# A change to a kernel

A Trainium2 kernel in Tile. Each change is traced through the code before it is run; then its result is given, and at the end why.

## The inputs

From the reference program:

~~~python
D_MODEL = 2048
BATCH = 1
SEQ = 256
DEPTH = 1
S5_WIDTH = D_MODEL // 4
S5_GROUP = 16
S5_GROUPS = S5_WIDTH // S5_GROUP
S5_STATE = 64
LRU_WIDTH = 3 * D_MODEL // 4
LRU_HEADS = 12
LRU_HEAD_DIM = LRU_WIDTH // LRU_HEADS
CONV_WIDTH = 4
LRU_C = 8.0
IN_COLS = S5_WIDTH + 2 * LRU_WIDTH + 2 * D_MODEL
MOE_GROUPS = 4
EXPERTS_PER_GROUP = 8
N_EXPERTS = MOE_GROUPS * EXPERTS_PER_GROUP
TOP_K = 2
EXPERT_FF = D_MODEL // 8
NORM_EPS = 1e-6
kernel_name = 'hybrid_s5_rglru_hmoe_block'
~~~

The reference program's inputs, by name, type and shape:

~~~text
x: float32 [1, 256, 2048]
norm_mix_w: float32 [1, 2048]
w_in: float32 [1, 2048, 7680]
b_gate: float32 [1, 4096]
s5_lam_re: float32 [1, 32, 64]
s5_lam_im: float32 [1, 32, 64]
s5_log_step: float32 [1, 32]
s5_b_re: float32 [1, 32, 64, 16]
s5_b_im: float32 [1, 32, 64, 16]
s5_c_re: float32 [1, 32, 16, 64]
s5_c_im: float32 [1, 32, 16, 64]
s5_d: float32 [1, 512]
s5_w_glu: float32 [1, 512, 512]
s5_b_glu: float32 [1, 512]
lru_conv_w: float32 [1, 4, 1536]
lru_conv_b: float32 [1, 1536]
lru_w_a: float32 [1, 12, 128, 128]
lru_b_a: float32 [1, 1536]
lru_w_x: float32 [1, 12, 128, 128]
lru_b_x: float32 [1, 1536]
lru_lambda: float32 [1, 1536]
w_proj_s5: float32 [1, 512, 2048]
w_proj_lru: float32 [1, 1536, 2048]
w_out: float32 [1, 2048, 2048]
norm_ffn_w: float32 [1, 2048]
w_router_group: float32 [1, 2048, 4]
b_router_group: float32 [1, 4]
w_router_expert: float32 [1, 2048, 32]
b_router_expert: float32 [1, 32]
w_e_gate: float32 [1, 32, 2048, 256]
w_e_up: float32 [1, 32, 2048, 256]
w_e_down: float32 [1, 32, 256, 2048]
norm_final_w: float32 [2048]
~~~

## The kernel

This version passes the check below. Parts that the changes do not touch are left out, as marked.

~~~python
import math
from contextlib import ExitStack
import concourse.bass as bass
import concourse.tile as tile
from concourse import mybir
from concourse.masks import make_identity
from concourse._compat import with_exitstack
F32 = mybir.dt.float32
F32R = mybir.dt.float32r
BF16 = mybir.dt.bfloat16
I32 = mybir.dt.int32
AF = mybir.ActivationFunctionType
ALU = mybir.AluOpType
AX = mybir.AxisListType
PSUM = bass.MemoryType.PSUM
DRAM = bass.MemoryType.DRAM
P = 128
T = 256
D = 2048
KD = 16
HEADS = 12
EPS = 1e-6
MAGIC = 12582912.0
LN2_HI = 0.693359375
LN2_LO = -2.12194440e-4
TWO_PI = (6.28125, 0.0019350051879882812, 2.0 * math.pi - 6.28125 - 0.0019350051879882812)
# ... lines 27 to 47 left out
):
    nc = tc.nc
    V, A, G, PE = nc.vector, nc.scalar, nc.gpsimd, nc.tensor
    AHEAD = 4000
    const = ctx.enter_context(tc.tile_pool(name="const", bufs=1))
    units = ctx.enter_context(tc.tile_pool(name="units", bufs=1))
    psum = ctx.enter_context(tc.tile_pool(name="psum", bufs=1, space=PSUM))
    dram = ctx.enter_context(tc.tile_pool(name="dram", bufs=1, space=DRAM))
    x1_d = dram.tile([T, D], F32, name="x1_d")
    uid = [0]
    def nm(s):
        uid[0] += 1
        return f"{s}_{uid[0]}"
    def acc_bank():
        return psum.tile([P, 512], F32, tag="acc", bufs=4, name=nm("acc"))
    def mid_bank():
        return psum.tile([P, 512], F32, tag="mid", bufs=2, name=nm("mid"))
    def aux_bank():
        return psum.tile([P, 512], F32, tag="aux", bufs=2, name=nm("aux"))
    ident = const.tile([P, P], F32, name="ident")
    make_identity(nc, ident)
    prm = const.tile([P, C_END], F32, name="prm")
    mhalf = const.tile([P, 2], F32, name="mhalf")
    V.memset(mhalf, -0.5)
    def col(c, i=0):
        return prm[:, c + i:c + i + 1]
    def split(src, n, pool=units, eng=V):
        hi = pool.tile([P, 1024], F32R, tag="whi", bufs=4, name=nm("whi"))
        lo = pool.tile([P, 1024], F32R, tag="wlo", bufs=4, name=nm("wlo"))
        with tc.high_priority(AHEAD):
            A.activation(hi[:, :n], src, AF.Copy)
            eng.tensor_tensor(lo[:, :n], src, hi[:, :n].bitcast(F32), op=ALU.subtract)
        return hi, lo
    def mm3(ps, whi, wlo, ahi, alo, first, last):
        PE.matmul(ps, whi, ahi, start=first, stop=False)
        PE.matmul(ps, whi, alo, start=False, stop=False)
        PE.matmul(ps, wlo, ahi, start=False, stop=last)
    def mm3w(ps, ahi, alo, whi, wlo, first, last):
        PE.matmul(ps, ahi, whi, start=first, stop=False)
        PE.matmul(ps, alo, whi, start=False, stop=False)
        PE.matmul(ps, ahi, wlo, start=False, stop=last)
    def rsqrt_small(pool, v, n, tag, between=None):
        r = pool.tile([P, n], F32, tag=tag, name=nm(tag))
        t = pool.tile([P, n], F32, tag=tag + "t", name=nm(tag))
        G.tensor_tensor(r, v, mhalf[:, :n], op=ALU.pow)
        if between is not None:
            between()
        V.tensor_tensor(t, r, r, op=ALU.mult)
        V.tensor_tensor(t, t, v, op=ALU.mult)
        V.tensor_scalar(t, t, -0.5, 1.5, op0=ALU.mult, op1=ALU.add)
        V.tensor_tensor(r, r, t, op=ALU.mult)
        return r
    mraw = ctx.enter_context(tc.tile_pool(name="mraw", bufs=1, reuse_waits="tile"))
    left = ExitStack()
    right = ExitStack()
    brp = left.enter_context(tc.tile_pool(name="brp", bufs=1, reuse_waits="tile"))
    hp = right.enter_context(tc.tile_pool(name="hp", bufs=1, side="right", reuse_waits="tile"))
    tb_ = right.enter_context(tc.tile_pool(name="tb_", bufs=1, side="right", reuse_waits="tile"))
    br_hi = brp.tile([P, KD, T], F32R, name="br_hi")
    br_lo = brp.tile([P, KD, T], F32R, name="br_lo")
    hT_hi = hp.tile([P, KD, T], F32R, name="hT_hi")
    hT_lo = hp.tile([P, KD, T], F32R, name="hT_lo")
    part = hp.tile([P, KD, T], F32, name="part")
    last_dma = [None]
    def load_unit(src, n):
        raw = mraw.tile([P, 2048], F32, tag="raw", bufs=3, name=nm("raw"))
        with tc.high_priority(AHEAD):
            last_dma[0] = nc.sync.dma_start(raw[:, :n], src).ins
        return raw
    rb = tb_.tile([P, T], F32, name="rb")
    with tc.tile_pool(name="xp", bufs=1, side="right", reuse_waits="tile") as xp:
        ones = xp.tile([P, P], F32, name="ones")
        V.memset(ones, 1.0)
        xt = xp.tile([P, KD, T], F32, name="xt")
        nc.gpsimd.dma_start(prm, prm_d)
        ssp = aux_bank()[:, :T]
        first_raw = mraw.tile([P, 2048], F32, tag="raw", bufs=3, name="raw_first")
# ... lines 125 to 133 left out
        for k4 in range(4):
            ks = slice(4 * k4, 4 * k4 + 4)
            sq = xp.tile([P, 4, T], F32, tag="sq", bufs=2, name=nm("sq"))
# ... lines 137 to 139 left out
        vv = xp.tile([P, T], F32, name="vv")
        t_ = xp.tile([P, T], F32, name="t_")
# ... lines 142 to 144 left out
        V.tensor_tensor(t_, rb, rb, op=ALU.mult)
        V.tensor_tensor(t_, t_, vv, op=ALU.mult)
        V.tensor_scalar(t_, t_, -0.5, 1.5, op0=ALU.mult, op1=ALU.add)
        V.tensor_tensor(rb, rb, t_, op=ALU.mult)
        for k in range(KD):
            xs = xp.tile([P, T], F32, tag="xs", bufs=2, name=nm("xs"))
# ... lines 151 to 155 left out
    wk = wks.enter_context(tc.tile_pool(name="wk", bufs=1, side="right", reuse_waits="tile"))
    half_b = tb_.tile([P, C_LAM - C_BGATE], F32, name="half_b")
    V.tensor_scalar(half_b, prm[:, C_BGATE:C_LAM], 0.5, None, op0=ALU.mult)
    def hcol(c, i=0):
        c = c - C_BGATE
        return half_b[:, c + i:c + i + 1]
    def exp_parts(z, n, tag):
        t = lambda s, dt=F32: wk.tile([P, n], dt, name=nm(tag + s))
        zc, kf, r, q = t("zc"), t("kf"), t("r"), t("q")
        V.tensor_scalar(zc, z, 88.0, -87.0, op0=ALU.min, op1=ALU.max)
        V.tensor_scalar(kf, zc, math.log2(math.e), MAGIC, op0=ALU.mult, op1=ALU.add)
        V.tensor_scalar(kf, kf, MAGIC, None, op0=ALU.subtract)
# ... lines 168 to 173 left out
        V.tensor_scalar(ei, kf, 127.0, None, op0=ALU.add)
        V.tensor_scalar(eo, ei, 23, None, op0=ALU.logical_shift_left)
        return eo.bitcast(F32), q
    zin = wk.tile([P, 28], F32, name="zin")
# ... lines 178 to 181 left out
    ex = wk.tile([P, 28], F32, name="ex")
    V.scalar_tensor_tensor(ex, q0, 1.0, E0, op0=ALU.add, op1=ALU.mult)
    step = ex[:, 0:16]
    ey = ex[:, 16:28]
    lw = wk.tile([P, 12], F32, name="lw")
    lw2 = wk.tile([P, 12], F32, name="lw2")
    sp = wk.tile([P, 12], F32, name="sp")
    V.tensor_scalar(lw, ey, 2.0, None, op0=ALU.add)
    V.reciprocal(lw, lw)
    V.tensor_tensor(lw, lw, ey, op=ALU.mult)
    V.tensor_tensor(lw2, lw, lw, op=ALU.mult)
# ... lines 193 to 195 left out
    V.scalar_tensor_tensor(sp, sp, 2.0, lw, op0=ALU.add, op1=ALU.mult)
    nl = wk.tile([P, 12], F32, name="nl")
    V.tensor_scalar(nl, prm[:, C_LAM:C_LAM + 12], -1.0, 0.0, op0=ALU.mult, op1=ALU.max)
    V.tensor_tensor(sp, sp, nl, op=ALU.add)
    sp2 = tb_.tile([P, 12], F32, name="sp2")
    sp4n = tb_.tile([P, 12], F32, name="sp4n")
    V.tensor_scalar(sp2, sp, 2.0, None, op0=ALU.mult)
    V.tensor_scalar(sp4n, sp, -4.0, None, op0=ALU.mult)
    t16 = lambda s: wk.tile([P, 16], F32, name=nm(s))
    lre, lim = prm[:, C_LRE:C_LRE + 16], prm[:, C_LIM:C_LIM + 16]
    zr, th = t16("zr"), t16("th")
    V.tensor_tensor(zr, lre, step, op=ALU.mult)
    V.tensor_tensor(th, lim, step, op=ALU.mult)
    E1, q1 = exp_parts(zr, 16, "e1")
    rho, rm1 = tb_.tile([P, 16], F32, name="rho"), t16("rm1")
    V.scalar_tensor_tensor(rho, q1, 1.0, E1, op0=ALU.add, op1=ALU.mult)
    V.tensor_tensor(rm1, q1, E1, op=ALU.mult)
# ... lines 213 to 215 left out
    V.tensor_scalar(kt, kt, MAGIC, None, op0=ALU.subtract)
# ... lines 217 to 219 left out
    V.tensor_scalar(hx, hx, 0.5, None, op0=ALU.mult)
    V.tensor_tensor(y2, hx, hx, op=ALU.mult)
# ... lines 222 to 227 left out
    V.scalar_tensor_tensor(sn, sn, 1.0, hx, op0=ALU.add, op1=ALU.mult)
    V.tensor_scalar(cs, cs, 1.0, None, op0=ALU.add)
    omc, nre, nim, den = t16("omc"), t16("nre"), t16("nim"), t16("den")
    cre, cim, ta, tb = t16("cre"), t16("cim"), t16("ta"), t16("tb")
    LOC = 17
    loc_c = tb_.tile([P, 16, LOC], F32, name="loc_c")
    loc_s = tb_.tile([P, 16, LOC], F32, name="loc_s")
    blk_c = tb_.tile([P, 16, LOC], F32, name="blk_c")
    blk_s = tb_.tile([P, 16, LOC], F32, name="blk_s")
    V.tensor_tensor(omc, sn, sn, op=ALU.mult)
    V.tensor_scalar(omc, omc, 2.0, None, op0=ALU.mult)
    V.tensor_scalar(loc_c[:, :, 1], omc, -1.0, 1.0, op0=ALU.mult, op1=ALU.add)
    V.scalar_tensor_tensor(loc_s[:, :, 1], sn, 2.0, cs, op0=ALU.mult, op1=ALU.mult)
    V.tensor_tensor(nre, rho, omc, op=ALU.mult)
    V.tensor_tensor(nre, rm1, nre, op=ALU.subtract)
    V.tensor_tensor(nim, rho, loc_s[:, :, 1], op=ALU.mult)
    V.tensor_tensor(den, lre, lre, op=ALU.mult)
    V.tensor_tensor(ta, lim, lim, op=ALU.mult)
    V.tensor_tensor(den, den, ta, op=ALU.add)
    V.reciprocal(den, den)
    V.tensor_tensor(ta, nre, lre, op=ALU.mult)
    V.tensor_tensor(tb, nim, lim, op=ALU.mult)
    V.tensor_tensor(ta, ta, tb, op=ALU.add)
    V.tensor_tensor(cre, ta, den, op=ALU.mult)
    V.tensor_tensor(ta, nim, lre, op=ALU.mult)
    V.tensor_tensor(tb, nre, lim, op=ALU.mult)
    V.tensor_tensor(ta, ta, tb, op=ALU.subtract)
    V.tensor_tensor(cim, ta, den, op=ALU.mult)
    bt = tb_.tile([P, 4, 2, P], F32, name="bt")
    cp = tb_.tile([P, 16, 2, 32], F32, name="cp")
    if True:
        s5bc = wk.tile([P, 4, 16, 16], F32, name="s5bc")
        nc.gpsimd.dma_start(s5bc, s5bc_d)
        bpad = wk.tile([P, 2, 16, 32], F32, name="bpad")
        G.memset(bpad, 0.0)
        G.memset(cp, 0.0)
        b1 = wk.tile([P, 16, 16], F32, name="b1")
        b2 = wk.tile([P, 16, 16], F32, name="b2")
# ... lines 266 to 276 left out
        for c in range(4):
            ps = aux_bank()
            for ri in range(2):
                PE.transpose(ps[:, ri * P:(ri + 1) * P],
                             bpad[:, ri, 4 * c:4 * c + 4, :].rearrange("p s i -> p (s i)"), ident)
            A.activation(bt[:, c], ps[:, :2 * P].rearrange("p (r n) -> p r n", r=2), AF.Copy)
    pt1 = wk.tile([P, 16, 8], F32, name="pt1")
    pt2 = wk.tile([P, 16, 8], F32, name="pt2")
# ... lines 285 to 306 left out
    V.tensor_tensor(rho16, rho, rho, op=ALU.mult)
    for _ in range(3):
        V.tensor_tensor(rho16, rho16, rho16, op=ALU.mult)
    d_loc = tb_.tile([P, 16, 16], F32, name="d_loc")
    d_blk = tb_.tile([P, 16, 16], F32, name="d_blk")
# ... lines 312 to 317 left out
    mp = mps.enter_context(tc.tile_pool(name="mp", bufs=1, side="right", reuse_waits="tile"))
    def in_unit(u, a_hi=hT_hi, a_lo=hT_lo, raw=None):
        raw = load_unit(w_in[u], 2048) if raw is None else raw
        ps = acc_bank()[:, :T]
        for hf in range(2):
            hi, lo = split(raw[:, hf * 1024:(hf + 1) * 1024], 1024)
            for kk in range(8):
                k = hf * 8 + kk
                cs_ = slice(kk * P, (kk + 1) * P)
                mm3(ps, hi[:, cs_], lo[:, cs_], a_hi[:, k, :], a_lo[:, k, :], k == 0, k == KD - 1)
        return ps
    uT = tb_.tile([P, 4, T], F32, name="uT")
    def s5_chunk(c):
        yps[c] = aux_bank()
        SB = 2
        for sb in range(4 // SB):
            bz = mp.tile([P, 2, SB, T], F32, tag="bz", bufs=2, name=nm("bz"))
            gz = mp.tile([P, 2, SB, T], F32, tag="gz", bufs=2, name=nm("gz"))
            s0 = 4 * c + sb * SB
            for i in range(SB):
                s = s0 + i
                q = s % 4
                rows = slice(32 * q, 32 * q + 32)
                ps = mid_bank()
                for ri in range(2):
                    PE.matmul(ps[:, ri * T:(ri + 1) * T], bt[rows, c, ri, :], uT[rows, c, :], start=True, stop=True,
                              tile_position=(32 * q, 0))
                p3 = ps.rearrange("p (r j t) -> p r j t", r=2, t=16)
                lc = loc_c[:, s, None, 0:16].to_broadcast([P, 16, 16])
                ls = loc_s[:, s, None, 0:16].to_broadcast([P, 16, 16])
                tt = mp.tile([P, 2, T], F32, tag="st", bufs=2, name=nm("st"))
# ... lines 349 to 356 left out
            d3 = mp.tile([P, SB * T], F32, tag="d3", bufs=1, name=nm("d3"))
            A.activation(d3.rearrange("p (s j t) -> p s j t", s=SB, t=16),
                         d_loc[:, s0:s0 + SB, None, :].to_broadcast([P, SB, 16, 16]), AF.Copy)
            bz4 = bz.rearrange("p r s (j t) -> p r s j t", t=16)
            gz4 = gz.rearrange("p r s (j t) -> p r s j t", t=16)
            def scan():
                for ri in range(2):
                    V.tensor_tensor_scan(gz[:, ri].rearrange("p s t -> p (s t)"), d3,
                                         bz[:, ri].rearrange("p s t -> p (s t)"), 0.0, op0=ALU.mult, op1=ALU.add)
            scan()
            w = lambda: mp.tile([P, SB, 16], F32, tag="cw", bufs=8, name=nm("cw"))
# ... lines 368 to 398 left out
            tr = mp.tile([P, SB, T], F32, tag="st", bufs=2, name=nm("so"))
            ti = mp.tile([P, SB, T], F32, tag="st", bufs=2, name=nm("so"))
# ... lines 401 to 406 left out
            for i in range(SB):
                s = s0 + i
                q = s % 4
                for ri in range(2):
                    PE.matmul(yps[c][32 * q:32 * q + 32, :T], cp[:, s, ri, :], bz[:, ri, i, :],
                              start=(ri == 0), stop=(ri == 1), tile_position=(0, 32 * q))
        V.scalar_tensor_tensor(uT[:, c, :], uT[:, c, :], col(C_S5D, c), yps[c][:, :T], op0=ALU.mult, op1=ALU.add)
    yps = {}
    for c in range(4):
        ps = in_unit(c, br_hi, br_lo, first_raw if c == 0 else None)
        with tc.high_priority(AHEAD):
            V.tensor_tensor(uT[:, c, :], ps, rb, op=ALU.mult)
    s5_chunk(0)
    lps_ = ExitStack()
    lp = lps_.enter_context(tc.tile_pool(name="lp", bufs=1, reuse_waits="tile"))
    HB = 3
    def lt(tag, n=T, dt=F32, bufs=1):
        return lp.tile([P, n], dt, tag=tag, bufs=bufs, name=nm(tag))
    def lru_head(h, ps_in, p_):
        wax = lt("wax", 2 * P)
        with tc.high_priority(AHEAD):
            nc.sync.dma_start(wax, w_ax[h])
        whi, wlo = lt("waxh", 2 * P, F32R), lt("waxl", 2 * P, F32R)
        A.activation(whi, wax, AF.Copy)
        V.tensor_tensor(wlo, wax, whi.bitcast(F32), op=ALU.subtract)
        xc = lt("xc", bufs=3)
        with tc.high_priority(AHEAD):
            A.activation(xc, ps_in, AF.Identity, bias=col(C_CONVB, h), scale=col(C_CONVW, 36 + h))
            for k in range(3):
# ... lines 436 to 438 left out
        xh, xl = lt("xh", dt=F32R), lt("xl", dt=F32R)
        A.activation(xh, xc, AF.Copy)
        V.tensor_tensor(xl, xc, xh.bitcast(F32), op=ALU.subtract)
        ps = mid_bank()
        for w in range(2):
            cs_ = slice(w * P, (w + 1) * P)
            mm3(ps[:, w * T:(w + 1) * T], whi[:, cs_], wlo[:, cs_], xh, xl, True, True)
        tr, ti = lt("tr", bufs=3), lt("ti", bufs=4)
        A.activation(tr, ps[:, :T], AF.Tanh, bias=hcol(C_BA, h), scale=0.5)
        A.activation(ti, ps[:, T:], AF.Tanh, bias=hcol(C_BX, h), scale=0.5)
        a_ = lt("a", bufs=4)
        A.activation(p_, tr, AF.Tanh, bias=sp2[:, h:h + 1], scale=sp2[:, h:h + 1])
        A.activation(a_, tr, AF.Exp, bias=sp4n[:, h:h + 1], scale=sp4n[:, h:h + 1])
        V.scalar_tensor_tensor(a_, a_, 1.0, p_, op0=ALU.add, op1=ALU.mult)
        V.scalar_tensor_tensor(a_, a_, -2.0, p_, op0=ALU.add, op1=ALU.mult)
        V.scalar_tensor_tensor(ti, ti, 1.0, xc, op0=ALU.add, op1=ALU.mult)
        return ti, a_
    def lru_tail(h, ti, a_, p_):
        V.scalar_tensor_tensor(p_, a_, 2.0, p_, op0=ALU.add, op1=ALU.mult)
        V.memset(p_[:, 0:1], 0.5)
        A.activation(a_, a_, AF.Copy, bias=1.0)
        V.tensor_tensor(ti, ti, p_, op=ALU.mult)
        V.tensor_tensor_scan(p_, a_, ti, 0.0, op0=ALU.mult, op1=ALU.add)
        V.tensor_tensor(p_, p_, part[:, 4 + h, :], op=ALU.mult)
        A.activation(br_hi[:, 4 + h, :], p_, AF.Copy)
        V.tensor_tensor(br_lo[:, 4 + h, :], p_, br_hi[:, 4 + h, :].bitcast(F32), op=ALU.subtract)
    def gate_lru(d):
        ps = in_unit(44 + d)
        with tc.high_priority(AHEAD):
            A.activation(part[:, d, :], ps, AF.Tanh, bias=hcol(C_BGATE, 16 + d), scale=0.5)
    for b in range(HEADS // HB):
        for i in range(HB):
            h = HB * b + i
            ps = in_unit(16 + h)
            with tc.high_priority(AHEAD):
                A.activation(part[:, 4 + h, :], ps, AF.Gelu_apprx_tanh)
        pb = lt("pb", HB * T, bufs=2).rearrange("p (h t) -> p h t", h=HB)
# ... lines 476 to 480 left out
        A.activation(pb, pb, AF.Sqrt, scale=0.25)
# ... lines 482 to 487 left out
    gsp = gsp_.enter_context(tc.tile_pool(name="gsp", bufs=1, reuse_waits="tile"))
    gs5 = gsp.tile([P, KD, T], F32, name="gs5")
    s5_chunk(2)
    for d in range(HEADS, KD):
        gate_lru(d)
    s5_chunk(3)
    for d in range(KD):
        raw = load_unit(w_plru[d], 1536)
        ps = acc_bank()[:, :T]
        for hf in range(2):
            hi, lo = split(raw[:, hf * 768:(hf + 1) * 768], 768)
            for kk in range(6):
                k = hf * 6 + kk
                cs_ = slice(kk * P, (kk + 1) * P)
                mm3(ps, hi[:, cs_], lo[:, cs_], br_hi[:, 4 + k, :], br_lo[:, 4 + k, :], k == 0, k == HEADS - 1)
        V.scalar_tensor_tensor(part[:, d, :], part[:, d, :], 1.0, ps, op0=ALU.add, op1=ALU.mult)
    for d in range(KD):
        ps = in_unit(28 + d)
        with tc.high_priority(AHEAD):
            A.activation(gs5[:, d, :], ps, AF.Tanh, bias=hcol(C_BGATE, d), scale=0.5)
    y_hi = mp.tile([P, 4, T], F32R, tag="bz", bufs=2, name="y_hi")
    y_lo = mp.tile([P, 4, T], F32R, tag="gz", bufs=2, name="y_lo")
    A.activation(uT, uT, AF.Gelu_apprx_tanh)
    A.activation(y_hi, uT, AF.Copy)
    V.tensor_tensor(y_lo, uT, y_hi.bitcast(F32), op=ALU.subtract)
    raw = load_unit(w_glu, 2048)
    for hf in range(2):
        hi, lo = split(raw[:, hf * 1024:(hf + 1) * 1024], 1024)
        for oo in range(2):
            o = 2 * hf + oo
            ps = acc_bank()[:, :T]
            for k in range(4):
                cs_ = slice((oo * 4 + k) * P, (oo * 4 + k + 1) * P)
                mm3(ps, hi[:, cs_], lo[:, cs_], y_hi[:, k, :], y_lo[:, k, :], k == 0, k == 3)
            tg = mp.tile([P, T], F32, tag="st", bufs=2, name=nm("tg"))
            A.activation(tg, ps, AF.Tanh, bias=hcol(C_BGLU, o), scale=0.5)
            V.scalar_tensor_tensor(tg, tg, 1.0, uT[:, o, :], op0=ALU.add, op1=ALU.mult)
            A.activation(br_hi[:, o, :], tg, AF.Copy, scale=0.5)
            V.scalar_tensor_tensor(br_lo[:, o, :], tg, 0.5, br_hi[:, o, :].bitcast(F32), op0=ALU.mult, op1=ALU.subtract)
    def mg(d):
        d = 4 + d if d < HEADS else d - HEADS
        return br_hi[:, d, :], br_lo[:, d, :]
    def merge(d):
        mh, ml = mg(d)
        v = part[:, d, :]
        A.activation(mh, v, AF.Copy, scale=0.5)
        V.scalar_tensor_tensor(ml, v, 0.5, mh.bitcast(F32), op0=ALU.mult, op1=ALU.subtract)
    for d4 in (3, 0, 1, 2):
        raw = load_unit(w_ps5[d4], 2048)
        for hf in range(2):
            hi, lo = split(raw[:, hf * 1024:(hf + 1) * 1024], 1024)
            for dd in range(2):
                d = 4 * d4 + 2 * hf + dd
                ps = acc_bank()[:, :T]
                for k in range(4):
                    cs_ = slice((dd * 4 + k) * P, (dd * 4 + k + 1) * P)
                    mm3(ps, hi[:, cs_], lo[:, cs_], br_hi[:, k, :], br_lo[:, k, :], k == 0, k == 3)
                tg = mp.tile([P, T], F32, tag="st", bufs=2, name=nm("tg"))
                V.scalar_tensor_tensor(tg, gs5[:, d, :], 1.0, ps, op0=ALU.add, op1=ALU.mult)
                V.tensor_tensor(part[:, d, :], tg, part[:, d, :], op=ALU.add)
                if d < HEADS:
                    merge(d)
    for d in range(HEADS, KD):
        merge(d)
    mps.close()
    gsp_.close()
    right.close()
    eraw = ctx.enter_context(tc.tile_pool(name="eraw", bufs=1, side="right", reuse_waits="tile"))
    rts = ExitStack()
    rt = rts.enter_context(tc.tile_pool(name="rt", bufs=1, side="right", reuse_waits="tile"))
    NE = 11
    ring = [(eraw, "eraw", NE)] * NE + [(mraw, "raw", 3)] * 3
    once = []
    loads = [0]
    early = {}
    order = [(0, 0), (0, 1), (0, 2), (0, 3), (1, 0), (1, 1), (1, 2), (1, 3), (0, 4), (0, 5), (2, 0), (2, 1)]
    PRE = {}
    for i in range(NE):
        PRE.setdefault((3, 3, 6, 6, 9, 9, 12, 12, 15, 15, 15)[i], []).append(order[i])
    def load_exp(e, j, q, pieces=(2048,)):
        if q == 0 and (e, j) in early:
            return early[e, j]
        if loads[0] >= len(ring) and once:
            pool, tag, bufs = once.pop()
        else:
            pool, tag, bufs = ring[loads[0] % len(ring)]
            loads[0] += 1
        raw = pool.tile([P, 2048], F32, tag=tag, bufs=bufs, name=nm("eraw"))
        a = 0
        for n in pieces:
            nc.sync.dma_start(raw[:, a:a + n], w_exp[e][:, j * 2048 + a:j * 2048 + a + n])
            a += n
        return raw
    x1 = rt.tile([P, 2, D], F32, tag="x1", name="x1")
    wr = rt.tile([P, KD, 36], F32, name="wr")
    rbias = rt.tile([P, 36], F32, name="rbias")
    with tc.high_priority(AHEAD):
        for h in range(2):
            nc.sync.dma_start(x1[:, h, :], x[h * P:(h + 1) * P, :])
        nc.gpsimd.dma_start(wr, wr_d)
        nc.gpsimd.dma_start(rbias, br_d.to_broadcast([P, 36]))
    V.tensor_tensor(wr, wr, prm[:, C_NFFN:C_NFFN + KD, None].to_broadcast([P, KD, 36]), op=ALU.mult)
    ss1 = rt.tile([P, 2, 4], F32, name="ss1")
    lgp = [mid_bank() for _ in range(2)]
    for nb in range(4):
        ps = [acc_bank() for _ in range(2)]
        for kg in range(4):
            raw = load_unit(w_out[nb, kg], 2048)
            for e, j in PRE.get(4 * nb + kg, ()):
                with tc.issue_after(last_dma[0]):
                    early[e, j] = load_exp(e, j, 0)
            for hf in range(2):
                hi, lo = split(raw[:, hf * 1024:(hf + 1) * 1024], 1024)
                for h in range(2):
                    for kk in range(2):
                        k = 4 * kg + 2 * hf + kk
                        cs_ = slice(kk * 512, (kk + 1) * 512)
                        mh, ml = mg(k)
                        ts_ = slice(h * P, (h + 1) * P)
                        mm3w(ps[h], mh[:, ts_], ml[:, ts_], hi[:, cs_], lo[:, cs_], k == 0, k == KD - 1)
        ns = slice(nb * 512, (nb + 1) * 512)
        with tc.high_priority(2 * AHEAD if nb == 3 else 0):
            for h in range(2):
                V.tensor_tensor(x1[:, h, ns], ps[h], x1[:, h, ns], op=ALU.add)
                pt = aux_bank()
                for kk in range(4):
                    PE.transpose(pt[:, kk * P:(kk + 1) * P], x1[:, h, nb * 512 + kk * P: nb * 512 + (kk + 1) * P], ident)
                xT = rt.tile([P, 4, P], F32, tag="xT", bufs=2, name=nm("xT"))
                if h == 0:
                    V.tensor_copy(xT, pt.rearrange("p (k t) -> p k t", k=4))
                else:
                    A.activation(xT, pt.rearrange("p (k t) -> p k t", k=4), AF.Copy)
                for kk in range(4):
                    k = 4 * nb + kk
                    PE.matmul(lgp[h][:, :36], xT[:, kk, :], wr[:, k, :], start=(k == 0), stop=(k == KD - 1))
            for h in range(2):
                A.activation(ps[h], x1[:, h, ns], AF.Square, accum_out=ss1[:, h, nb:nb + 1])
                nc.gpsimd.dma_start(x1_d[h * P:(h + 1) * P, ns], x1[:, h, ns])
    left.close()
    mo = ctx.enter_context(tc.tile_pool(name="mo", bufs=1, reuse_waits="tile"))
    eraw2 = rts.enter_context(tc.tile_pool(name="eraw2", bufs=1, reuse_waits="tile"))
    once += [(eraw2, "eraw2", 2)] * 2
    urgent = ExitStack()
    urgent.enter_context(tc.high_priority(2 * AHEAD))
    iota4 = mo.tile([P, 4], F32, name="iota4")
    G.iota(iota4, [[1, 4]], base=-64, channel_multiplier=0, allow_small_or_imprecise_dtypes=True)
    iota8 = mo.tile([P, 8], F32, name="iota8")
    G.iota(iota8, [[1, 8]], base=-64, channel_multiplier=0, allow_small_or_imprecise_dtypes=True)
    tri = mo.tile([P, P], BF16, name="tri")
    ones_b = mo.tile([P, P], BF16, name="ones_b")
    V.memset(ones_b, 1.0)
    G.affine_select(tri, ones_b, pattern=[[1, P]], compare_op=ALU.is_gt, fill=0.0, base=0, channel_multiplier=-1)
    val = mo.tile([P, 2, 10], F32, name="val")
    for h in range(2):
        G.iota(val[:, h, 0:1], [[1, 1]], base=1 + h * P, channel_multiplier=1, allow_small_or_imprecise_dtypes=True)
    ssum = mo.tile([P, 2], F32, name="ssum")
    V.tensor_reduce(ssum, ss1, axis=AX.X, op=ALU.add)
    V.tensor_scalar(ssum, ssum, 1.0 / D, EPS, op0=ALU.mult, op1=ALU.add)
    rstd = rsqrt_small(mo, ssum, 2, "rr")
    lg = mo.tile([P, 2, 36], F32, name="lg")
    for h in range(2):
        V.scalar_tensor_tensor(lg[:, h, :], lgp[h][:, :36], rstd[:, h:h + 1], rbias, op0=ALU.mult, op1=ALU.add)
    V.tensor_copy(val[:, :, 1], rstd)
    def bc(ap2, n):
        return ap2[:, :, None].to_broadcast([P, 2, n])
    def first_max(src, n, iota, tag, dt=F32):
        m = mo.tile([P, 2], F32, name=nm(tag + "m"))
        V.tensor_reduce(m, src, axis=AX.X, op=ALU.max)
        eq = mo.tile([P, 2, n], F32, name=nm(tag + "e"))
        V.tensor_tensor(eq, src, bc(m, n), op=ALU.is_equal)
        io = iota[:, None, :].to_broadcast([P, 2, n])
        V.scalar_tensor_tensor(eq, eq, -64.0, io, op0=ALU.mult, op1=ALU.add)
        ix = mo.tile([P, 2], F32, name=nm(tag + "i"))
        V.tensor_reduce(ix, eq, axis=AX.X, op=ALU.min)
        oh = mo.tile([P, 2, n], dt, name=nm(tag + "o"))
        V.scalar_tensor_tensor(oh, io, -64.0, bc(ix, n), op0=ALU.add, op1=ALU.is_equal)
        return m, ix, oh
    gl = lg[:, :, 0:4]
    gmax, gidx, goh = first_max(gl, 4, iota4, "g", BF16)
    pps = aux_bank()
    PE.matmul(pps[:, 0:4], tri, goh[:, 0, :], start=True, stop=True)
    PE.matmul(pps[:, 4:8], tri, goh[:, 1, :], start=True, stop=False)
    PE.matmul(pps[:, 4:8], ones_b, goh[:, 0, :], start=False, stop=True)
    posw = mo.tile([P, 2, 4], F32, name="posw")
    V.tensor_tensor(posw, goh, pps[:, 0:8].rearrange("p (h g) -> p h g", h=2), op=ALU.mult)
    key = mo.tile([P, 2], F32, name="key")
    V.tensor_reduce(key, posw, axis=AX.X, op=ALU.add)
    V.scalar_tensor_tensor(key, gidx, 256.0, key, op0=ALU.mult, op1=ALU.add)
    urgent.close()
    def experts_weights():
        ge = mo.tile([P, 2, 4], F32, name="ge")
        V.tensor_tensor(ge, gl, bc(gmax, 4), op=ALU.subtract)
        A.activation(ge, ge, AF.Exp)
        gtop = mo.tile([P, 2], F32, name="gtop")
        V.tensor_reduce(gtop, ge, axis=AX.X, op=ALU.add)
        V.reciprocal(gtop, gtop)
        es4 = mo.tile([P, 2, 4, 8], F32, name="es4")
        V.tensor_tensor(es4, lg[:, :, 4:36].rearrange("p h (g e) -> p h g e", g=4),
                        goh[:, :, :, None].to_broadcast([P, 2, 4, 8]), op=ALU.mult)
        es = mo.tile([P, 2, 8], F32, name="es")
        V.tensor_reduce(es, es4.rearrange("p h g e -> p h e g"), axis=AX.X, op=ALU.add)
        m1, _, oh1 = first_max(es, 8, iota8, "x")
        V.scalar_tensor_tensor(es, oh1, -1e30, es, op0=ALU.mult, op1=ALU.add)
        m2, _, oh2 = first_max(es, 8, iota8, "y")
        dd = mo.tile([P, 2], F32, name="dd")
        V.tensor_tensor(dd, m2, m1, op=ALU.subtract)
        A.activation(dd, dd, AF.Exp)
        w1 = mo.tile([P, 2], F32, name="w1")
        V.tensor_scalar(w1, dd, 1.0, None, op0=ALU.add)
        V.reciprocal(w1, w1)
        V.tensor_tensor(w1, w1, gtop, op=ALU.mult)
        V.tensor_tensor(dd, dd, w1, op=ALU.mult)
        V.tensor_tensor(oh1, oh1, bc(w1, 8), op=ALU.mult)
        V.tensor_tensor(oh2, oh2, bc(dd, 8), op=ALU.mult)
        V.tensor_tensor(val[:, :, 2:10], oh1, oh2, op=ALU.add)
    cnti = mo.tile([P, 1], I32, name="cnti")
    def group_sizes():
        cps = acc_bank()
        PE.matmul(cps[:, 0:4], ones_b, goh[:, 0, :], start=True, stop=False)
        PE.matmul(cps[:, 0:4], ones_b, goh[:, 1, :], start=False, stop=True)
        cnt = mo.tile([P, 1], F32, name="cnt")
        V.tensor_reduce(cnt, cps[:, 0:4], axis=AX.X, op=ALU.max)
        V.tensor_copy(cnti, cnt)
    second = {}
    def moe_pass(q):
        iotag = (rt if q == 0 else second["pool"]).tile([P, 4, P], F32, bufs=2 if q == 0 else 1, tag="xT" if q == 0 else "xgh", name=nm("iotag"))
        G.iota(iotag, [[256, 4], [1, P]], base=128 * q - 128 * 256, channel_multiplier=0,
               allow_small_or_imprecise_dtypes=True)
        sel = (rt if q == 0 else second["pool"]).tile([P, 2, 4, P], F32, tag="sel" if q == 0 else "xg", name=nm("sel"))
        sl = mo.tile([P, 4, 10], F32, tag="sl", name=nm("sl"))
        gi = mo.tile([P, 4], I32, tag="gi", name=nm("gi"))
        si = mo.tile([P, 4], I32, tag="si", name=nm("si"))
        tm = mo.tile([P, 4], F32, tag="tm", name=nm("tm"))
        rc = mo.tile([P, 4, 8], F32, tag="rc", name=nm("rc"))
        last_sel = [None]
        def places(gs):
            n = len(gs)
            g0 = gs[0]
            for h in range(2):
                last_sel[0] = V.tensor_scalar(sel[:, h, g0:g0 + n, :], iotag[:, g0:g0 + n, :], key[:, h:h + 1], None,
                                              op0=ALU.is_equal).ins
        def slots():
            sps = acc_bank()
            for g in range(4):
                for h in range(2):
                    PE.matmul(sps[:, 10 * g:10 * g + 10], sel[:, h, g, :], val[:, h, :], start=(h == 0), stop=(h == 1))
            V.tensor_copy(sl, sps[:, :40].rearrange("p (g c) -> p g c", g=4))
            V.tensor_scalar(gi, sl[:, :, 0], -1.0, 0.0, op0=ALU.add, op1=ALU.max)
            V.tensor_scalar(tm, sl[:, :, 0], 0.0, 4096.0, op0=ALU.is_equal, op1=ALU.mult)
            V.scalar_tensor_tensor(si, sl[:, :, 0], -1.0, tm, op0=ALU.add, op1=ALU.add)
            V.tensor_tensor(rc, sl[:, :, 2:10], sl[:, :, 1:2].to_broadcast([P, 4, 8]), op=ALU.mult)
        xg, xgh, xgl = {}, {}, {}
        def pool_of(g):
            return mo if g % 2 == 0 else second["pool"]
        def gather(g):
            xg[g] = second["pool"].tile([P, D], F32, tag="xg" if g % 2 else "xg0", name=nm("xg"))
            G.indirect_dma_start(out=xg[g], out_offset=None, in_=x1_d,
                                 in_offset=bass.IndirectOffsetOnAxis(ap=gi[:, g:g + 1], axis=0))
        def turn(g, direct=False):
            xgh[g] = pool_of(g).tile([P, KD, P], F32R, tag="xgh", name=nm("xgh"))
            xgl[g] = pool_of(g).tile([P, KD, P], F32R, tag="xgl", name=nm("xgl"))
            for k4 in range(4):
                pt = acc_bank() if direct else aux_bank()
                for kk in range(4):
                    k = 4 * k4 + kk
                    dst, ks = pt[:, kk * P:(kk + 1) * P], slice(k * P, (k + 1) * P)
                    if direct:
                        for h in range(2):
                            PE.matmul(dst, x1[:, h, ks], sel[:, h, g, :], start=(h == 0), stop=(h == 1))
                    else:
                        PE.transpose(dst, xg[g][:, ks], ident)
                for kk in range(4):
                    k = 4 * k4 + kk
                    src = pt[:, kk * P:(kk + 1) * P]
                    A.activation(xgh[g][:, k, :], src, AF.Copy, scale=col(C_NFFN, k))
                    V.scalar_tensor_tensor(xgl[g][:, k, :], src, col(C_NFFN, k), xgh[g][:, k, :].bitcast(F32),
                                           op0=ALU.mult, op1=ALU.subtract)
        acts = {}
        def gate_up(e, mid=None):
            g = e // 8
            ps = mid_bank()
            for pt_ in range(4):
                raw = load_exp(e, pt_, q)
                for qq in range(2):
                    hi, lo = split(raw[:, qq * 1024:(qq + 1) * 1024], 1024)
                    for kk in range(2):
                        k = 4 * pt_ + 2 * qq + kk
                        cs_ = slice(kk * 512, (kk + 1) * 512)
                        mm3w(ps, xgh[g][:, k, :], xgl[g][:, k, :], hi[:, cs_], lo[:, cs_], k == 0, k == KD - 1)
                if pt_ == 1 and mid is not None:
                    mid()
            ac = mo.tile([P, 256], F32, tag="ac", bufs=1, name=nm("ac"))
            with tc.high_priority(2 * AHEAD):
                A.activation(ac, ps[:, 0:256], AF.Silu, scale=sl[:, g, 1:2])
                V.scalar_tensor_tensor(ac, ps[:, 256:512], rc[:, g, e % 8:e % 8 + 1], ac, op0=ALU.mult, op1=ALU.mult)
            acts[e] = ac
        aT = {}
        def turn_act(e):
            pt = aux_bank()
            for f in range(2):
                PE.transpose(pt[:, f * P:(f + 1) * P], acts[e][:, f * P:(f + 1) * P], ident)
            if q == 0 and e < 2:
                both = rt.tile([P, 2, D], F32R, tag="x1", name=nm("both"))
                ah, al = both[:, 0, 0:256], both[:, 0, 256:512]
            elif e < 31:
                ah = second["pool"].tile([P, 256], F32R, tag="ah", bufs=1, name=nm("ah"))
                al = second["pool"].tile([P, 256], F32R, tag="al", bufs=1, name=nm("al"))
            else:
                both = mo.tile([P, KD, P], F32R, tag="xgh", name="both").rearrange("p k n -> p (k n)")
                ah, al = both[:, 0:256], both[:, 256:512]
            with tc.high_priority(2 * AHEAD):
                A.activation(ah, pt[:, :256], AF.Copy)
                V.tensor_tensor(al, pt[:, :256], ah.bitcast(F32), op=ALU.subtract)
            aT[e] = (ah, al)
        og = {}
        def down(e, mid=None):
            g, j = e // 8, e % 8
            if j == 0:
                og[g] = [acc_bank() for _ in range(4)]
                if g == 3:
                    for nb in range(1, 4):
                        PE.matmul(og[g][nb], ident, xg[g][:, nb * 512:(nb + 1) * 512], start=True, stop=False)
            ah, al = aT[e]
            for f in range(2):
                sizes = [1024] * 2 if e < 31 else [1024, 512, 512] if f else [1024] * 2
                raw = load_exp(e, 4 + f, q, sizes if e == 31 else [2048])
                fs = slice(f * P, (f + 1) * P)
                at = 0
                for n in sizes:
                    hi, lo = split(raw[:, at:at + n], n, eng=G if e == 31 and f == 0 and at else V)
                    for nn in range(n // 512):
                        cs_ = slice(nn * 512, (nn + 1) * 512)
                        mm3w(og[g][at // 512 + nn], ah[:, fs], al[:, fs], hi[:, cs_], lo[:, cs_],
                             j == 0 and f == 0 and (g < 3 or at + nn == 0), j == 7 and f == 1)
                    at += n
                if f == 0 and mid is not None:
                    mid()
        def finish(g):
            wfin = second["wfin"]
            st = mo.tile([P, 4], F32, tag="st4", bufs=2, name=nm("st4"))
            s1 = mo.tile([P, 1], F32, tag="s1", bufs=2, name=nm("s1"))
            def rms():
                V.tensor_reduce(s1, st, axis=AX.X, op=ALU.add)
                var = V.tensor_scalar(s1, s1, 1.0 / D, EPS, op0=ALU.mult, op1=ALU.add).ins
                return rsqrt_small(mo, s1, 1, "rf"), var
            bank = lambda nb: slice(nb * 512, (nb + 1) * 512)
            if g < 3:
                res = xg[g]
                for nb in range(4):
                    V.tensor_tensor(res[:, bank(nb)], og[g][nb], res[:, bank(nb)], op=ALU.add)
                    A.activation(og[g][nb], res[:, bank(nb)], AF.Square, accum_out=st[:, nb:nb + 1])
                r, _ = rms()
                V.scalar_tensor_tensor(res, res, r, wfin, op0=ALU.mult, op1=ALU.mult)
                scatter(g, res, 0, D)
                return
            res = second["pool"].tile([P, D], F32, tag="xg0", name="res")
            first, junk = xg[g][:, bank(0)], xg[g]
            V.tensor_tensor(first, og[g][0], first, op=ALU.add)
            V.scalar_tensor_tensor(junk[:, bank(1)], first, 1.0, first, op0=ALU.mult, op1=ALU.mult, accum_out=st[:, 0:1])
            for nb in range(1, 4):
                A.activation(junk[:, bank(2)], og[g][nb], AF.Square, accum_out=st[:, nb:nb + 1])
            r, var = rms()
            with tc.issue_after(var):
                for nb in (2, 3):
                    V.tensor_tensor(res[:, bank(nb)], og[g][nb], wfin[:, bank(nb)], op=ALU.mult)
            V.tensor_scalar(res[:, bank(2)], res[:, bank(2)], r, None, op0=ALU.mult)
            A.activation(res[:, bank(3)], res[:, bank(3)], AF.Copy, scale=r)
            for nb in (0, 1):
                V.scalar_tensor_tensor(res[:, bank(nb)], og[g][nb] if nb else first, r, wfin[:, bank(nb)], op0=ALU.mult, op1=ALU.mult)
            n = D // 2
            one = scatter(g, res, n, D)
            two = scatter(g, res, 0, n)
            tc.declare_no_dep(two.ins, one.ins, reason="different columns")
        def scatter(g, res, a, b):
            return G.indirect_dma_start(out=out, out_offset=bass.IndirectOffsetOnAxis(ap=si[:, g:g + 1], axis=0),
                                        in_=res[:, a:b], in_offset=None, element_offset=a,
                                        bounds_check=T - 1, oob_is_err=False)
        with tc.high_priority(2 * AHEAD):
            places([0])
            if q == 0:
                turn(0, True)
            with tc.issue_after(last_sel[0]):
                if q == 0:
                    experts_weights()
                places([1, 2, 3])
            slots()
        if q == 0:
            group_sizes()
        else:
            gather(0)
            turn(0)
        for e in range(33):
            if e == 3 and q == 0:
                rts.close()
                second["pool"] = mo2 = ctx.enter_context(tc.tile_pool(name="mo2", bufs=1, reuse_waits="tile"))
                second["wfin"] = wfin = mo2.tile([P, D], F32, name="wfin")
                gather(0)
                nc.gpsimd.dma_start(wfin, wfin_d.to_broadcast([P, D]))
            if e < 32:
                if e % 8 == 4 and e < 24:
                    gather(e // 8 + 1)
                gate_up(e, (lambda: turn_act(e - 1)) if e else None)
                if e % 8 == 6 and e < 24:
                    turn(e // 8 + 1)
            if e:
                down(e - 1, (lambda: turn_act(31)) if e == 31 else None)
                if e % 8 == 0:
                    finish(e // 8 - 1)
    moe_pass(0)
    big = nc.values_load(cnti[0:1, 0:1], min_val=0, max_val=T)
    with tc.If(big > P):
        moe_pass(1)
def _layout(i):
    import numpy as np
    c = np.ascontiguousarray
    def cols(a):
        return np.asarray(a).reshape(-1, P).T
    def st(a):
        return np.asarray(a).reshape(16, 2, 64).transpose(1, 2, 0).reshape(P, 16)
    a = {k: np.asarray(v) for k, v in i.items()}
    prm = np.concatenate([
        cols(a["norm_mix_w"][0]), cols(a["b_gate"][0]), cols(a["s5_d"][0]), cols(a["s5_b_glu"][0]),
        cols(a["lru_conv_w"][0]), cols(a["lru_conv_b"][0]), cols(a["lru_b_a"][0]), cols(a["lru_b_x"][0]),
        cols(a["lru_lambda"][0]), cols(a["norm_ffn_w"][0]),
        st(a["s5_lam_re"][0]), st(a["s5_lam_im"][0]),
        st(np.broadcast_to(a["s5_log_step"][0][:, None], (32, 64))),
    ], axis=1)
    bre, bim = (a[n][0].reshape(16, 2, 64, 16).transpose(1, 2, 0, 3).reshape(P, 256) for n in ("s5_b_re", "s5_b_im"))
    cre, cim = (a[n][0].reshape(16, 2, 16, 64).transpose(1, 3, 0, 2).reshape(P, 256) for n in ("s5_c_re", "s5_c_im"))
    s5bc = np.concatenate([bre, bim, cre, cim], axis=1).reshape(P, 4, 16, 16)
    wr = np.concatenate([a["w_router_group"][0], a["w_router_expert"][0]], axis=1)
    wr = wr.reshape(KD, P, 36).transpose(1, 0, 2)
    br = np.concatenate([a["b_router_group"][0], a["b_router_expert"][0]])[None, :]
    w_in = a["w_in"][0].reshape(KD, P, 60, P).transpose(2, 1, 0, 3).reshape(60, P, 2048)
    w_ax = np.concatenate([a["lru_w_a"][0], a["lru_w_x"][0]], axis=2)
    w_glu = a["s5_w_glu"][0].reshape(4, P, 4, P).transpose(1, 2, 0, 3).reshape(P, 2048)
    w_ps5 = a["w_proj_s5"][0].reshape(4, P, 4, 4, P).transpose(2, 1, 3, 0, 4).reshape(4, P, 2048)
    w_plru = a["w_proj_lru"][0].reshape(HEADS, P, KD, P).transpose(2, 1, 0, 3).reshape(KD, P, 1536)
    w_out = a["w_out"][0].reshape(4, 4, P, 4, 512).transpose(3, 0, 2, 1, 4).reshape(4, 4, P, 2048)
    gu = np.concatenate([a["w_e_gate"][0], a["w_e_up"][0]], axis=2)
    gu = gu.reshape(32, KD, P, 512).transpose(0, 2, 1, 3).reshape(32, P, KD * 512)
    dn = a["w_e_down"][0].reshape(32, 2, P, D).transpose(0, 2, 1, 3).reshape(32, P, 2 * D)
    w_exp = np.concatenate([gu, dn], axis=2)
    xT = a["x"][0].reshape(T, KD, P).transpose(2, 1, 0)
    arrays = [a["x"][0], xT, prm, s5bc, wr, br, a["norm_final_w"][None, :], w_in, w_ax, w_glu, w_ps5, w_plru, w_out, w_exp]
    return [c(v) for v in arrays]
_NAMES = ["x", "xT", "prm", "s5bc", "wr", "br", "wfin", "w_in", "w_ax", "w_glu", "w_ps5", "w_plru", "w_out", "w_exp"]
def build(nc, laid):
    args = [nc.dram_tensor(f"in_{n}_dram", v.shape, mybir.dt.from_np(v.dtype), kind="ExternalInput").ap()
            for n, v in zip(_NAMES, laid)]
    args.append(nc.dram_tensor("out_0_dram", (T, D), F32, kind="ExternalOutput").ap())
    with tile.TileContext(nc, schedule_with_timeline_sim=True) as tc:
        block_kernel(tc, *args)
def kernel(**inputs):
    import concourse.bacc as _bacc
    from concourse.bass_utils import run_bass_kernel_spmd as _run
    nc = _bacc.Bacc("TRN2", target_bir_lowering=False, num_devices=1)
    laid = _layout(inputs)
    build(nc, laid)
    r = _run(nc, [{f"in_{n}_dram": v for n, v in zip(_NAMES, laid)}], core_ids=[0])
    return r.results[0]["out_0_dram"].reshape(1, T, D)
~~~

## The check

Each version is built for the chip and then run in the instruction-level simulator with its race detector on. The run must end, and the outputs must be finite and agree with the reference within bounds. A version can fail by a data race, a semaphore race, a deadlock, NaN or inf, wrong values, a read of memory that it has not written, or a refusal by the build. The simulator fills memory that was never written with NaN and refuses most reads of bytes that still belong to an earlier tile. Tile gives a tile its slot at its first write; tiles of one tag take their slots in the order in which the code first writes them, while other ready work may be reordered; a deadlock over slots is found when the kernel is built. The race detector takes semaphore waits and drains, with what follows from them, as order. Queue order serves between TensorE's matmuls and transposes, except in the row-tile case below; on another engine it does not order a compute instruction's write after an earlier compute instruction's read, whatever the distance. It also counts as data races, when nothing orders them, two engines on one PSUM bank and 32-partition quadrant, reads included; two matmuls from different row tiles of one tiling mode into one bank and quadrant; and two Pool instructions in which different Q7 cores both read or both write the same 16 partitions, the cores being counted from each operand's start partition. A wait on an engine's compute instruction covers its earlier compute instructions. Most reads of SBUF or PSUM bytes last written under another tensor's name are refused, padding included.

## Change 1, to the kernel above

~~~diff
--- before.py
+++ after.py
@@ -587,39 +587,46 @@
         nc.gpsimd.dma_start(wr, wr_d)
         nc.gpsimd.dma_start(rbias, br_d.to_broadcast([P, 36]))
     V.tensor_tensor(wr, wr, prm[:, C_NFFN:C_NFFN + KD, None].to_broadcast([P, KD, 36]), op=ALU.mult)
-    ss1 = rt.tile([P, 2, 4], F32, name="ss1")
+    ss1 = rt.tile([P, 2, 5], F32, name="ss1")
     lgp = [mid_bank() for _ in range(2)]
-    for nb in range(4):
-        ps = [acc_bank() for _ in range(2)]
-        for kg in range(4):
-            raw = load_unit(w_out[nb, kg], 2048)
-            for e, j in PRE.get(4 * nb + kg, ()):
+    blocks = [(0, 512), (512, 512), (1024, 512), (1536, 256), (1792, 256)]
+    unit = 0
+    for nb, (n0, nw) in enumerate(blocks):
+        ps = [acc_bank()[:, :nw] for _ in range(2)]
+        kw = 1024 // nw
+        for k0 in range(0, KD, 2 * kw):
+            raw = load_unit(w_out[unit // 4, unit % 4], 2048)
+            for e, j in PRE.get(unit, ()):
                 with tc.issue_after(last_dma[0]):
                     early[e, j] = load_exp(e, j, 0)
+            unit += 1
             for hf in range(2):
                 hi, lo = split(raw[:, hf * 1024:(hf + 1) * 1024], 1024)
                 for h in range(2):
-                    for kk in range(2):
-                        k = 4 * kg + 2 * hf + kk
-                        cs_ = slice(kk * 512, (kk + 1) * 512)
+                    for kk in range(kw):
+                        k = k0 + kw * hf + kk
+                        cs_ = slice(kk * nw, (kk + 1) * nw)
                         mh, ml = mg(k)
                         ts_ = slice(h * P, (h + 1) * P)
                         mm3w(ps[h], mh[:, ts_], ml[:, ts_], hi[:, cs_], lo[:, cs_], k == 0, k == KD - 1)
-        ns = slice(nb * 512, (nb + 1) * 512)
-        with tc.high_priority(2 * AHEAD if nb == 3 else 0):
+        ns = slice(n0, n0 + nw)
+        with tc.high_priority(2 * AHEAD if nb == 4 else 0):
             for h in range(2):
                 V.tensor_tensor(x1[:, h, ns], ps[h], x1[:, h, ns], op=ALU.add)
-                pt = aux_bank()
-                for kk in range(4):
-                    PE.transpose(pt[:, kk * P:(kk + 1) * P], x1[:, h, nb * 512 + kk * P: nb * 512 + (kk + 1) * P], ident)
-                xT = rt.tile([P, 4, P], F32, tag="xT", bufs=2, name=nm("xT"))
-                if h == 0:
-                    V.tensor_copy(xT, pt.rearrange("p (k t) -> p k t", k=4))
-                else:
-                    A.activation(xT, pt.rearrange("p (k t) -> p k t", k=4), AF.Copy)
-                for kk in range(4):
-                    k = 4 * nb + kk
-                    PE.matmul(lgp[h][:, :36], xT[:, kk, :], wr[:, k, :], start=(k == 0), stop=(k == KD - 1))
+            for k0 in range(0, nw // P, 2):
+                for h in range(2):
+                    pt = aux_bank()
+                    for kk in range(2):
+                        c0 = n0 + (k0 + kk) * P
+                        PE.transpose(pt[:, kk * P:(kk + 1) * P], x1[:, h, c0:c0 + P], ident)
+                    xT = rt.tile([P, 2, P], F32, tag="xT", bufs=3, name=nm("xT"))
+                    if h == 0:
+                        V.tensor_copy(xT, pt[:, :2 * P].rearrange("p (k t) -> p k t", k=2))
+                    else:
+                        A.activation(xT, pt[:, :2 * P].rearrange("p (k t) -> p k t", k=2), AF.Copy)
+                    for kk in range(2):
+                        k = n0 // P + k0 + kk
+                        PE.matmul(lgp[h][:, :36], xT[:, kk, :], wr[:, k, :], start=(k == 0), stop=(k == KD - 1))
             for h in range(2):
                 A.activation(ps[h], x1[:, h, ns], AF.Square, accum_out=ss1[:, h, nb:nb + 1])
                 nc.gpsimd.dma_start(x1_d[h * P:(h + 1) * P, ns], x1[:, h, ns])
@@ -633,6 +640,8 @@
     G.iota(iota4, [[1, 4]], base=-64, channel_multiplier=0, allow_small_or_imprecise_dtypes=True)
     iota8 = mo.tile([P, 8], F32, name="iota8")
     G.iota(iota8, [[1, 8]], base=-64, channel_multiplier=0, allow_small_or_imprecise_dtypes=True)
+    iota_p = mo.tile([P, P], F32, name="iota_p")
+    G.iota(iota_p, [[1, P]], base=0, channel_multiplier=0, allow_small_or_imprecise_dtypes=True)
     tri = mo.tile([P, P], BF16, name="tri")
     ones_b = mo.tile([P, P], BF16, name="ones_b")
     V.memset(ones_b, 1.0)
@@ -710,9 +719,6 @@
         V.tensor_copy(cnti, cnt)
     second = {}
     def moe_pass(q):
-        iotag = (rt if q == 0 else second["pool"]).tile([P, 4, P], F32, bufs=2 if q == 0 else 1, tag="xT" if q == 0 else "xgh", name=nm("iotag"))
-        G.iota(iotag, [[256, 4], [1, P]], base=128 * q - 128 * 256, channel_multiplier=0,
-               allow_small_or_imprecise_dtypes=True)
         sel = (rt if q == 0 else second["pool"]).tile([P, 2, 4, P], F32, tag="sel" if q == 0 else "xg", name=nm("sel"))
         sl = mo.tile([P, 4, 10], F32, tag="sl", name=nm("sl"))
         gi = mo.tile([P, 4], I32, tag="gi", name=nm("gi"))
@@ -720,12 +726,10 @@
         tm = mo.tile([P, 4], F32, tag="tm", name=nm("tm"))
         rc = mo.tile([P, 4, 8], F32, tag="rc", name=nm("rc"))
         last_sel = [None]
-        def places(gs):
-            n = len(gs)
-            g0 = gs[0]
+        def places(g):
             for h in range(2):
-                last_sel[0] = V.tensor_scalar(sel[:, h, g0:g0 + n, :], iotag[:, g0:g0 + n, :], key[:, h:h + 1], None,
-                                              op0=ALU.is_equal).ins
+                last_sel[0] = V.tensor_scalar(sel[:, h, g, :], iota_p, float(256 * (g - 128) + 128 * q), key[:, h:h + 1],
+                                              op0=ALU.add, op1=ALU.is_equal).ins
         def slots():
             sps = acc_bank()
             for g in range(4):
@@ -863,13 +867,14 @@
                                         in_=res[:, a:b], in_offset=None, element_offset=a,
                                         bounds_check=T - 1, oob_is_err=False)
         with tc.high_priority(2 * AHEAD):
-            places([0])
+            places(0)
             if q == 0:
                 turn(0, True)
             with tc.issue_after(last_sel[0]):
                 if q == 0:
                     experts_weights()
-                places([1, 2, 3])
+                for g in range(1, 4):
+                    places(g)
             slots()
         if q == 0:
             group_sizes()
@@ -924,6 +929,8 @@
     w_ps5 = a["w_proj_s5"][0].reshape(4, P, 4, 4, P).transpose(2, 1, 3, 0, 4).reshape(4, P, 2048)
     w_plru = a["w_proj_lru"][0].reshape(HEADS, P, KD, P).transpose(2, 1, 0, 3).reshape(KD, P, 1536)
     w_out = a["w_out"][0].reshape(4, 4, P, 4, 512).transpose(3, 0, 2, 1, 4).reshape(4, 4, P, 2048)
+    narrow = a["w_out"][0][:, 1536:].reshape(2, 8, P, 2, 256).transpose(3, 0, 2, 1, 4).reshape(1, 4, P, 2048)
+    w_out = np.concatenate([w_out[:3], narrow])
     gu = np.concatenate([a["w_e_gate"][0], a["w_e_up"][0]], axis=2)
     gu = gu.reshape(32, KD, P, 512).transpose(0, 2, 1, 3).reshape(32, P, KD * 512)
     dn = a["w_e_down"][0].reshape(32, 2, P, D).transpose(0, 2, 1, 3).reshape(32, P, 2 * D)
~~~

### Trace

1. The diff, hunk by hunk.
 - `ss1` goes from [P,2,4] to [P,2,5] in `rt`.
 - The `w_out` loop becomes five column blocks: 512, 512, 512, 256 and 256. It touches tag "acc", the `raw` loads, `PRE` keyed by `unit`, and `mm3w` slices of width `nw`.
 - The router part uses two transposes per `aux_bank()`. `xT` becomes [P,2,P] with bufs=3, and `lgp` still accumulates over k.
 - `mo` gains `iota_p` [P,128] F32, written by `G.iota`.
 - `iotag` goes, both in `rt` (tag "xT") and in the second pool (tag "xgh").
 - `places(g)` takes one group and adds an immediate before `is_equal` against `key`.
 - `_layout` repacks the last 512 columns of `w_out` as `narrow`.

2. Unit counting. For nw=512, `kw`=2 and `range(0, 16, 4)` gives 4 units. For nw=256, `kw`=4 and `range(0, 16, 8)` gives 2 units. That is 4+4+4+2+2 = 16, so `w_out[unit // 4, unit % 4]` runs from [0,0] to [3,3]. `PRE` keys 3, 6, 9, 12 and 15 are looked up before `unit += 1`, so all 11 early loads are issued, as with `4 * nb + kg`.

3. Does the weight layout match the loop? `narrow` reshapes (2048, 512) to (2, 8, P, 2, 256), that is (unit, k in unit, row, block, column). `transpose(3,0,2,1,4)` gives (block, unit, row, k, column), and the reshape gives 4 units: block 0 units 0 and 1, then block 1 units 0 and 1.
 - Unit 12 (n0=1536, k0=0): hf=0, kk=0..3 reads k 0..3 at columns kk*256 of the first half; hf=1 reads k 4..7.
 - Unit 13 has k0=8 and reaches k=15 with `last` true.
 - Unit 15 does the same for n0=1792.
 - Units 0 to 11: k = k0 + 2*hf + kk with k0 = 0, 4, 8, 12, equal to the old 4*kg + 2*hf + kk.
 The `np.concatenate` shapes, (3,4,P,2048) and (1,4,P,2048), fit.

4. PSUM accumulation. Each `ps[h]` is its own "acc" bank, sliced to `nw`. `start` comes only at k==0 for that bank, and one group is open in it. The Trainium skill's PSUM page states that a `first_mm` clears the whole 2 KiB bank on the quadrants written; with one group per bank nothing else is lost. Columns 256..511 of a narrow bank are not read: the add and the Square both take `ps[h]`, which is 256 wide.

5. Can the acc slots stall? Five blocks take ten banks over 4 slots. Block 4 reuses the slots of block 2, released after its add and Square. `turn(0, True)` next needs the slots of block 3, whose Squares have normal priority while later work is urgent. Those Squares depend on block 3's adds alone, not on any router result or expert work, so they can run on ScalarE. No cycle appears.

6. Router trips. Block 0: k0=0 then 2, h=0 and 1. `c0` = 0, 128, then 256, 384; k = 0, 1, then 2, 3. Block 3: k = 12, 13. Block 4: c0 = 1792, 1920; k = 14, 15 with `stop`. Each `lgp[h]` bank receives k 0 to 15 in code order, with start at k=0 only. The copy reads `pt[:, :2 * P]`, exactly the two 128-column transposes written. `xT` is filled whole before the matmuls read it.

7. Slots for `pt` and `xT`: aux has 2 and `xT` has 3. A `pt` frees after its copy, an `xT` after its two matmuls; the copy of trip 4 needs the matmuls of trip 1, already earlier in code. High priority on block 4 cannot take a slot ahead of block 3, since first writes of one tag keep code order.

8. `ss1`: nb runs 0..4 and h 0..1, so all ten columns get an `accum_out` before `V.tensor_reduce(ssum, ss1, axis=AX.X, op=ALU.add)`. No column stays unwritten. The `x1_d` stores cover 0..2047 without a gap.

9. Selection values. Old: `iotag` = 128q - 32768 + 256g + p. New: p + 256(g-128) + 128q, the same number. `gidx` is -64 + (-64 + g) = g - 128, so `key` = 256(g-128) + position. Every quantity is an integer below 2^24 in size, exact in the fp32 ALU. Middle case g=2, q=1: 256*(-126) + 128 = -32128 plus p, correct for positions 128..255.

10. Operand legality. `places` mixes an immediate with a [P,1] fp32 pointer scalar. The Trainium skill's VectorE page lets a scalar operand be either kind, and the equal-dtype limit concerns two pointer scalars. Input, pointer and output start at partition 0, so the quadrant rule is quiet.

11. Ordering of `places`. `tc.issue_after(last_sel[0])` takes the h=1 instruction of `places(0)` on entry; the updates inside happen later and make no self edge. `turn(0, True)` reads only g=0, and `slots()` follows all eight writes to `sel`. `iota_p` is written by GpSimd and read by VectorE under one tile name, so Tile generates the wait. It lives in `mo`, which stays open, so pass 1 inside `tc.If` also reads live bytes.

12. Removal of `iotag`. In pass 0 the only other user of `rt` tag "xT" is the router. In pass 1 "xgh" of the second pool is now first taken by `turn(1)`. The wait that went protected `iotag`'s own bytes; `sel` still takes "xg" as before.

13. SBUF space is tight, so bytes per partition, padded to 32:
 - const: 512 + 864 (216 columns by the `_layout` list) + 32 = 1408.
 - units 32768, mraw 24576, eraw 90112. Running sum 148864.
 - mo: small tiles 3040 including `iota_p` 512, xgh and xgl 16384, ac 1024, st4, s1 and rf 192: 20640.
 - Early phase: eraw2 16384; rt = 16384 + 2304 + 160 + 64 + 3072 + 4096 = 26080. Total 211968.
 - Late phase: mo2 = wfin, xg, xg0, xgh, xgl 40960 + ah, al 2048 = 43008. Total 212512.
 The page's 224 - 16 = 208 KiB is 212992, leaving 480 before anything the builder keeps for itself.

14. Is 480 bytes safe if the builder keeps something for itself? The old early phase was 148864 + 20128 + 16384 + 27072 = 212448 and built. The new peak is 64 bytes above that, so only a reserve between 481 and 544 bytes would refuse it. Nothing printed points to one.

15. Pool queue. `G.iota(iota_p, ...)` lands on bytes once held by `br_hi` or `br_lo` and must wait for the PE reads of block 4. Those reads need weight DMAs from the sync queue and splits on ACT and VectorE, nothing queued behind this iota on Pool. All 128 partitions start at 0, so the core mapping matches its neighbours.

16. Weighing. No certain fault was met: layout, k order, accumulation, selection keys and waits agree. The riskiest new access is the VectorE read of `iota_p` in `places`, closed by the `G.iota(iota_p, ...)` write and by `mo` staying open. The remaining risk is a space refusal in the late phase, 480 bytes under 208 KiB. The forecast is a pass.

Verdict before the run: it passes the check (chance of passing: 87 in 100).

### Result

The version passed the check.

## Why change 1 passed

A near version produced NaN or inf:

~~~text
output 0 (1, 256, 2048): relative error nan (under 2e-2 is asked for); farthest at (0, 0, 0): nan for 13.771068572998047; 524288 of 524288 elements are not finite
~~~

From that version to this one:

~~~diff
--- before.py
+++ after.py
@@ -729,5 +729,5 @@
         def places(g):
             for h in range(2):
-                last_sel[0] = V.tensor_scalar(sel[:, h, g, :], iota_p, float(256 * (g - 64) + 128 * q) , key[:, h:h + 1],
+                last_sel[0] = V.tensor_scalar(sel[:, h, g, :], iota_p, float(256 * (g - 128) + 128 * q), key[:, h:h + 1],
                                               op0=ALU.add, op1=ALU.is_equal).ins
         def slots():
~~~

`places` could most easily have broken, because it replaces the `iotag` table with an immediate that must equal the bias inside `key`. `first_max` offsets twice: its iota starts at -64, and `eq` adds another -64 at the maximum, so `gidx` is g - 128 and `key` is 256 * (g - 128) plus the position. The passing line adds `float(256 * (g - 128) + 128 * q)` to `iota_p`, so slot p of group g meets exactly the token whose key it equals; all values are integers below 2^24 in size.

The near version used `g - 64`. Its slot numbers start at -16384, while the keys lie from -32768 to -31745, so `is_equal` matches nowhere and `sel` is all zero. Then `sl[:, :, 0]` is 0, `tm` is 4096 and `si` is 4095. Every scatter exceeds `bounds_check=T - 1`, and `oob_is_err=False` drops it silently. `out` is never written, which fits the message: 524288 of 524288 elements, that is 256 * 2048, are not finite. That these are the simulator's fill for unwritten memory is likely, since the message names no instruction. The deciding rule, equal offsets on both sides of the comparison, comes from the code.

On a chip. No chip run of this version is shown, and a pass in the simulator leaves that open.

The trace in hindsight. The forecast was right. Step 9 decided it: it derived `gidx` as g - 128 from the two -64 terms and matched the new immediate to the old `iotag` base, the very number the near version gets wrong. Steps 13 and 14 left one doubt, a builder reserve above the 480 bytes counted as free; the build's success settles that for this version. The build's success also settles the acc, aux and `xT` slot doubts of steps 5 and 7. Step 14 did not dismiss a reserve: the old version's build narrowed it to 481 to 544 bytes, and step 16 kept it as the remaining risk.

To carry over. When a comparison against a precomputed index table becomes an immediate plus a shared iota, derive the offset of the other operand from the code that builds it, and follow a match of zero rows through to a bounds-checked scatter that drops writes silently.
